# Two transformer blocks with convolution, three attention forms and gated feed-forward layers

A Trainium2 kernel in raw Bass, and a series of changes to it. Each change is traced through the code, then its result is given.

The kernel records one operation list per engine in `Program` and plays each list as that engine's queue, with every cross-engine order carried by semaphore counts held in `Point` objects. Weights stream through four `w_raw` slots loaded from sync; `cut` splits each slot into `w_hi` on scalar and `w_lo` on vector, two slots deep and two units ahead, and tensor multiplies the halves as three products in `three`. `rounds` records a loop body once, and `Point.value` adds the per-round increment to each wait inside it on a point of the same loop. Norms, softmaxes and gates run on scalar and vector between the matmuls, and several SBUF tiles share bytes through nested stacks. The last feed-forward layer hands each finished chunk to `write_out`, which transposes it in PSUM, copies it to SBUF and sends it out from gpsimd.

## The inputs

The reference program's inputs, by name, type and shape:

~~~text
x: float32 [1, 512, 1024]
positions: int32 [1, 512]
norm_mix_w: float32 [1, 1024]
w_in: float32 [1, 1024, 5888]
b_in: float32 [1, 5888]
conv_mix_w: float32 [1, 3, 1024]
w_conv_out: float32 [1, 1024, 1024]
w_attn_out: float32 [1, 512, 1024]
b_attn_out: float32 [1, 1024]
sinks: float32 [1, 8]
w_mix_out: float32 [1, 1024, 1024]
norm_ffn_w: float32 [1, 1024]
w_ffn_up: float32 [1, 1024, 5632]
ffn_conv_w: float32 [1, 3, 2816]
ffn_conv_b: float32 [1, 2816]
w_ffn_down: float32 [1, 2816, 1024]
norm_final_w: float32 [1024]
c_2: float32 [1, 1024]
w_mod_2: float32 [1, 1024, 9216]
b_mod_2: float32 [1, 9216]
g_ffn1_2: float32 [1, 1024]
w1_gate_2: float32 [1, 1024, 2816]
w1_up_2: float32 [1, 1024, 2816]
w1_down_2: float32 [1, 2816, 1024]
g_mix_2: float32 [1, 1024]
w_in_2: float32 [1, 1024, 3080]
b_f_2: float32 [1, 8]
g_q_2: float32 [1, 8, 64]
g_k_2: float32 [1, 8, 64]
w_o_2: float32 [1, 1024, 1024]
g_ffn2_2: float32 [1, 1024]
w2_gate_2: float32 [1, 1024, 2816]
w2_up_2: float32 [1, 1024, 2816]
w2_down_2: float32 [1, 2816, 1024]
~~~

## The kernel

This version passes the check below. Parts that the changes do not touch are left out, as marked.

~~~python
from contextlib import ExitStack, contextmanager
import numpy as np
import concourse.bass as bass
from concourse import mybir
from concourse.alu_op_type import AluOpType as ALU
ACT = mybir.ActivationFunctionType
F32 = mybir.dt.float32
F32R = mybir.dt.float32r
I32 = mybir.dt.int32
AX_X = mybir.AxisListType.X
P = 128
SEQ = 512
TB = SEQ // P
D_MODEL = 1024
KC = D_MODEL // P
HEAD_DIM = 64
D_FF = 2816
FF_TILES = D_FF // P
FF_PARTS = (8, 8, 6)
assert sum(FF_PARTS) == FF_TILES
N_SWA_HEADS = 8
IN1 = dict(cb=0, cc=1024, cx=2048, q=3072, k=3584, v=3712, gc=3840, ga=4864)
IN2 = dict(sq=0, sk=512, sv=1024, fq=1536, fk=2048, fv=2560, ff=3072)
N_FOX = 8
N_MOD = 9
EPS1 = 1e-5
EPS2 = 1e-6
MASKED = -1e30
ROPE_THETA = 10000.0
TWO_PI = 6.283185307179586
PI_A = 6.28125
PI_B = float(np.float32(TWO_PI - PI_A))
ROUND = 12582912.0
RAW_SLOTS = 4
CUT_SLOTS = 2
TRI_BANK = (0, 1, 2, 2)
TRI_COL = (0, 0, 0, 256)
TRI_OFF = (0, 512, 896, 1152)
TRI_N = (512, 384, 256, 128)
TRI = 1280
PACKED = ((0, 0, 512), (1, 512, 384), (2, 896, 384))
class Signal:
    def __init__(self, sem):
        self.sem, self.total, self.body = sem, 0, 0
class Point:
    def __init__(self, signal, base, k, loop, rounds_back=0):
        self.counter, self.base, self.k, self.loop, self.rounds_back = signal, base, k, loop, rounds_back
    def back(self, rounds=1):
        return Point(self.counter, self.base, self.k, self.loop, rounds)
    def value(self, loop, i):
        if self.loop is None:
            return self.base + self.k
        per = self.loop.per.get(self.counter, 0)
        if self.loop is loop:
            assert self.base + self.k > 0
            return self.base + self.k + (i * per if per else 0)
        return self.base + self.k + (self.loop.n - 1 - self.rounds_back) * per
class Loop:
    def __init__(self, n):
        self.n, self.per, self.ops = n, {}, {}
class Program:
    def __init__(self, signals, settled):
        self.settled = settled
        self.queues = {e: [] for e in ("sync", "scalar", "vector", "gpsimd", "tensor")}
        self.signals, self.loop = signals, None
    def _queue(self, eng):
        return self.loop.ops.setdefault(eng, []) if self.loop else self.queues[eng]
    def do(self, eng, fn, signal=None, inc=1):
        self._queue(eng).append(("do", fn, signal, inc))
        return self.mark(signal, inc) if signal else None
    def mark(self, signal, inc):
        if self.loop:
            signal.body += inc
        else:
            signal.total += inc
        return self.now(signal)
    def now(self, signal, offset=0):
        return Point(signal, signal.total, signal.body + offset, self.loop)
    def wait(self, eng, *points):
        for p in points:
            if p is not None:
                self._queue(eng).append(("wait", p))
    @contextmanager
    def rounds(self, n):
        loop = self.loop = Loop(n)
        yield
        self.loop = None
        for s in self.signals:
            if s.body:
                loop.per[s] = s.body
                s.total += n * s.body
                s.body = 0
        for eng, ops in loop.ops.items():
            self.queues[eng].append(("loop", loop, ops))
    def run(self, name, eng):
        held = name in ("sync", "scalar", "gpsimd")
        def play(ops, loop, i):
            run = []
            for op in ops:
                if op[0] == "wait":
                    run.append((op[1].counter.sem, op[1].value(loop, i)))
                    continue
                if held and not all(isinstance(v, int) for _, v in run):
                    run = [(s, v if isinstance(v, int) else eng.to_reg(v)) for s, v in run]
                    eng.wait_ge(self.settled.sem, 16)
                for sem, value in run:
                    eng.wait_ge(sem, value)
                run = []
                if op[0] == "do":
                    ins = op[1](eng, i)
                    if op[2]:
                        ins.then_inc(op[2].sem, op[3])
                else:
                    with eng.Fori(0, op[1].n) as j:
                        play(op[2], op[1], j)
            for sem, value in run:
                eng.wait_ge(sem, value)
        play(self.queues[name], None, None)
def one(t, k):
    return t[:, k, :] if isinstance(k, int) else t[:, bass.ds(k, 1), :].squeeze(1)
def col(t, k):
    return t[:, k:k + 1] if isinstance(k, int) else t[:, bass.ds(k, 1)]
VEC_TILES = (
    (("norm_mix_w", 8), ("b_in", 46), ("conv_mix_w", 24), ("b_attn_out", 8), ("norm_ffn_w", 8),
     ("norm_final_w", 8), ("g_ffn1_2", 8), ("g_mix_2", 8), ("g_ffn2_2", 8)),
    (("ffn_conv_w", 3 * FF_TILES), ("ffn_conv_b", FF_TILES), ("g_q_2", 4), ("g_k_2", 4), ("c_2", 8)),
    (("b_mod_2", N_MOD * KC),),
)
VEC = {}
for _t, _tile in enumerate(VEC_TILES):
    _r = _t * P
    for _name, _n in _tile:
        VEC[_name] = _r
        _r += _n
VEC_ROWS = [sum(n for _, n in tile) for tile in VEC_TILES]
C_IDENT, C_ROT, C_DUP, C_TRIU, C_TRIN, C_HEADS, C_LE, C_GT, C_FREQ = 0, 128, 256, 512, 640, 768, 896, 1024, 1152
N_CONST = C_FREQ + 1
def constants():
    c = np.zeros((P, N_CONST), np.float32)
    p, f = np.arange(P)[:, None], np.arange(P)[None, :]
    half = HEAD_DIM // 2
    c[:, C_IDENT:C_IDENT + P] = p == f
    c[:, C_ROT:C_ROT + P] = np.where(f % HEAD_DIM < half, -1.0 * (p == f + half), 1.0 * (p == f - half))
    for kv in range(2):
        c[:, C_DUP + kv * P:C_DUP + (kv + 1) * P] = p == HEAD_DIM * kv + f % HEAD_DIM
    c[:, C_TRIU:C_TRIU + P] = p <= f
    c[:, C_TRIN:C_TRIN + P] = -1.0 * (p >= f)
    c[:, C_HEADS:C_HEADS + P] = p // HEAD_DIM == f // HEAD_DIM
    c[:, C_LE:C_LE + P] = np.where(f <= p, MASKED, 0.0)
    c[:, C_GT:C_GT + P] = np.where(f > p, MASKED, 0.0)
    c[:, C_FREQ] = np.float32(ROPE_THETA) ** (-(2.0 * (np.arange(P) % half)).astype(np.float32) / HEAD_DIM)
    return c
def two_blocks(nc, d, out):
    ctx = ExitStack()
    with ctx:
        def sb(name, shape, dt=F32, stack=ctx):
            return stack.enter_context(nc.sbuf_tensor(name, shape, dt))
        signals = []
        def signal(name):
            s = Signal(ctx.enter_context(nc.semaphore(name)))
            signals.append(s)
            return s
        w_raw = [sb(f"w_raw{n}", [P, KC, P]) for n in range(RAW_SLOTS)]
        w_hi = [sb(f"w_hi{n}", [P, KC, P], F32R) for n in range(CUT_SLOTS)]
        w_lo = [sb(f"w_lo{n}", [P, KC, P], F32R) for n in range(CUT_SLOTS)]
        x = sb("x", [P, KC, SEQ])
        vec = sb("vec", [P, 3 * P])
# ... lines 168 to 182 left out
        ssum = sb("ssum", [P, SEQ])
        rstd = sb("rstd", [P, SEQ])
        t_a = [sb(f"t_a{n}", [P, SEQ + 2]) for n in range(2)]
        t_b = [sb(f"t_b{n}", [P, SEQ]) for n in range(2)]
        f_col = sb("f_col", [P, TB, N_FOX])
        u_hi = sb("u_hi", [P, KC, SEQ], F32R)
        u_lo = sb("u_lo", [P, KC, SEQ], F32R)
        with ExitStack() as r1:
            fq, fk, fv, sv = (sb(n, [P, KC // 2, SEQ], F32, r1) for n in ("fq", "fk", "fv", "sv"))
        with ExitStack() as r1:
            y_hi = sb("y_hi", [P, KC, SEQ], F32R, r1)
            y_lo = sb("y_lo", [P, KC, SEQ], F32R, r1)
            ctx.push(r1.pop_all())
        with ExitStack() as r2:
            x_in = sb("x_in", [P, TB, D_MODEL], F32, r2)
            vec_rows = sb("vec_rows", [P, 3, P], F32, r2)
        with ExitStack() as r2:
            sb("under_g_conv", [P, KC, SEQ], F32, r2)
            mod_raw = [sb(f"mod_raw{n}", [P, KC, P], F32, r2) for n in range(2)]
        with ExitStack() as r2:
            sq, sk = (sb(n, [P, KC // 2, SEQ], F32, r2) for n in ("sq", "sk"))
            wf_raw = sb("wf_raw", [P, KC, N_FOX], F32, r2)
            wf_hi = sb("wf_hi", [P, KC, N_FOX], F32R, r2)
            wf_lo = sb("wf_lo", [P, KC, N_FOX], F32R, r2)
            nf_hi = sb("nf_hi", [N_FOX, SEQ], F32R, r2)
            nf_lo = sb("nf_lo", [N_FOX, SEQ], F32R, r2)
            f_hi = sb("f_hi", [P, 2, SEQ], F32R, r2)
            f_lo = sb("f_lo", [P, 2, SEQ], F32R, r2)
        with ExitStack() as r2:
            g_conv = sb("g_conv", [P, KC, SEQ], F32, r2)
            q1 = sb("q1", [P, KC // 2, SEQ], F32, r2)
            k1 = sb("k1", [P, 2, SEQ], F32, r2)
            v1 = sb("v1", [P, TB, P], F32, r2)
            bv_row = sb("bv_row", [P, P], F32, r2)
            ctx.push(r2.pop_all())
        with ExitStack() as r3:
            mod_acc = sb("mod_acc", [P, N_MOD * KC, P], F32, r3)
# ... lines 220 to 234 left out
        ps = ctx.enter_context(nc.psum_tensor("ps", [P, 8, SEQ], F32))
        AUX = 7
        act = signal("act_done")
        dve = signal("dve_done")
        pool = signal("pool_done")
        pe = signal("pe_done")
        raw_in = [signal(f"raw_in{n}") for n in range(RAW_SLOTS)]
        hi_cut = signal("hi_cut")
        lo_cut = signal("lo_cut")
        unit_done = signal("unit_done")
        bank_free = [signal(f"bank_free{n}") for n in range(2)]
        x_landed, const_landed, vec_landed = signal("x_landed"), signal("const_landed"), signal("vec_landed")
        pos_landed, row_landed, wf_landed = signal("pos_landed"), signal("row_landed"), signal("wf_landed")
        mod_in = [signal(f"mod_in{n}") for n in range(2)]
        out_written = signal("out_written")
        pr = Program(signals, const_landed)
        do, wait, now = pr.do, pr.wait, pr.now
        S, A, V, G, T = "sync", "scalar", "vector", "gpsimd", "tensor"
        def a_fn(out_, in_, func, bias=0.0, scale=1.0, accum=None, sig=act):
            def fn(e, i):
                o, n, b, s, ac = (f(i) if callable(f) else f for f in (out_, in_, bias, scale, accum))
                kw = {"accum_out": ac} if ac is not None else {}
                return e.activation(o, n, func, bias=b, scale=s, **kw)
            return do(A, fn, sig)
        def v_tt(out_, a, b, op, sig=dve, eng=V):
            def fn(e, i):
                o, p_, q_ = (f(i) if callable(f) else f for f in (out_, a, b))
                return e.tensor_tensor(o, p_, q_, op)
            return do(eng, fn, sig)
        def v_ts(out_, a, s1, op0, s2=None, op1=None, sig=dve, eng=V):
            def fn(e, i):
                o, p_, c1, c2 = (f(i) if callable(f) else f for f in (out_, a, s1, s2))
                return e.tensor_scalar(o, p_, c1, c2, op0, op1) if op1 is not None else e.tensor_scalar(o, p_, c1, None, op0)
            return do(eng, fn, sig)
        def v_stt(out_, a, s, b, op0, op1, sig=dve):
            def fn(e, i):
                o, p_, c, q_ = (f(i) if callable(f) else f for f in (out_, a, s, b))
                return e.scalar_tensor_tensor(out=o, in0=p_, scalar=c, in1=q_, op0=op0, op1=op1)
            return do(V, fn, sig)
        def copy(eng, out_, in_, sig):
            def fn(e, i):
                o, n = (f(i) if callable(f) else f for f in (out_, in_))
                return e.activation(o, n, ACT.Copy) if eng == A else e.tensor_copy(o, n)
            return do(eng, fn, sig)
        def memset(eng, t, v, sig):
            return do(eng, lambda e, i: e.memset(t, v), sig)
        def dma(eng, dst, src, sig):
            def fn(e, i):
                return e.dma_start(dst(i) if callable(dst) else dst, src(i) if callable(src) else src)
            return do(eng, fn, sig, 16)
        def mm(out_, lhsT, rhs, start, stop=True, sig=None, skip=False):
            return do(T, lambda e, i: e.matmul(out_, lhsT, rhs, start=start, stop=stop, skip_group_check=skip), sig)
        def transpose(out_, in_, n, sig=None):
            return do(T, lambda e, i: e.transpose(out_, in_, consts[0:n, C_IDENT:C_IDENT + n]), sig)
        def three(out_, left, right, start, stop, sig=None, skip=False):
            mm(out_, left[0], right[0], start, skip, skip=skip and not start)
            mm(out_, left[0], right[1], False, skip, skip=skip)
            return mm(out_, left[1], right[0], False, stop or skip, sig, skip=skip)
        def vcol(name, k=0):
            return lambda i: col(vec, VEC[name] + (k(i) if callable(k) else k))
        def f32(t):
            return t.bitcast(F32)
        ring = {"u": 0, "lead": CUT_SLOTS}
        def strip(w, column, k0=0, n_k=KC):
            v = w.rearrange("(k p) n -> p k n", p=P)
            def at(i):
                c = column(i) if callable(column) else column
                return v[:, k0:k0 + n_k, c:c + P] if isinstance(c, int) else v[:, k0:k0 + n_k, bass.ds(c, P)]
            return at
        def cut(v):
            slot, c = v % RAW_SLOTS, v % CUT_SLOTS
            wait(A, now(raw_in[slot], 16))
            if v >= CUT_SLOTS:
                wait(A, now(unit_done))
            copy(A, w_hi[c][:, :, :], w_raw[slot][:, :, :], hi_cut)
            wait(V, now(hi_cut))
            v_tt(w_lo[c][:, :, :], w_raw[slot][:, :, :], f32(w_hi[c][:, :, :]), ALU.subtract, lo_cut)
        def unit(src, acts, n_k=KC, k0=0, tokens=False, ready=None, ahead=True, bank=None, part=None):
            u = ring["u"]
            slot, c = u % RAW_SLOTS, u % CUT_SLOTS
            b = u % 2 if bank is None else bank
            if u == 0:
                cut(0)
                cut(1)
            if u >= RAW_SLOTS:
                wait(S, now(lo_cut, 1 - RAW_SLOTS - ring["lead"]))
            dma(S, w_raw[slot][:, 0:n_k, :], src, raw_in[slot])
            wait(T, now(lo_cut, 1 - ring["lead"]))
            if u >= 2:
                wait(T, now(bank_free[u % 2]))
            ready = ready or {}
            last = None
            if not tokens:
                for k in range(n_k):
                    wait(T, ready.get(k))
                    last = three(ps[:, b, :], (w_hi[c][:, k, :], w_lo[c][:, k, :]),
                                 (acts[0][:, k0 + k, :], acts[1][:, k0 + k, :]), k == 0, k == n_k - 1,
                                 unit_done if k == n_k - 1 else None)
            else:
                for k in range(k0, k0 + n_k):
                    wait(T, ready.get(k))
                for tb in range(TB):
                    cols = slice(tb * P, (tb + 1) * P)
                    for k in range(n_k):
                        end = tb == TB - 1 and k == n_k - 1
                        start = k == 0 if part is None else (part == 0 and tb == 0 and k == 0)
                        last = three(ps[:, b, cols], (acts[0][:, k0 + k, cols], acts[1][:, k0 + k, cols]),
                                     (w_hi[c][:, k, :], w_lo[c][:, k, :]), start, k == n_k - 1,
                                     unit_done if end else None, skip=part is not None)
            ring["u"] += 1
            if ahead:
                cut(u + 2)
            else:
                ring["lead"] -= 1
            return b, last
        def rounds(n):
            @contextmanager
            def loop():
                u0 = ring["u"]
                with pr.rounds(n):
                    yield
                body = ring["u"] - u0
                assert body % RAW_SLOTS == 0
                ring["u"] += (n - 1) * body
            return loop()
        def bank(b):
            return ps[:, b, :]
        dma(S, consts[:, :], d["consts"], const_landed)
        x_tok = d["x"][0].rearrange("(t p) n -> p t n", p=P)
        for tb in range(TB):
            dma(S, x_in[:, tb, :], x_tok[:, tb, :], x_landed)
        for t, tile in enumerate(VEC_TILES):
            for name, n in tile:
                r = VEC[name] - t * P
                src = d[name]
                flat = src.rearrange(" ".join("abcd"[:len(src.shape)]) + " -> (" + " ".join("abcd"[:len(src.shape)]) + ")") \
                    if len(src.shape) > 1 else src
                dma(A, vec_rows[r:r + n, t, :], flat.rearrange("(r p) -> r p", p=P), vec_landed)
        pos32 = t_a[0][:, 2:2 + SEQ]
        dma(A, pos32.bitcast(I32), d["positions"].broadcast_to([P, SEQ]), pos_landed)
        dma(A, sink_c[:, :], d["sinks"].broadcast_to([P, N_SWA_HEADS]), row_landed)
        dma(A, bf_c[:, :], d["b_f_2"].broadcast_to([P, N_FOX]), row_landed)
        memset(G, ones[:, :], 1.0, pool)
        ones_set = memset(G, t_a[0][:, 0:2], 0.0, pool)
# ... lines 379 to 396 left out
        for c in range(KC):
# ... lines 398 to 402 left out
            wait(A, t)
            x_ready.append(copy(A, x[:, c, :], bank(b), act))
        def add_square(c, s, x_done, first=False):
            wait(A, x_done)
            wait(A, now(dve))
            sq_done = a_fn(t_b[s][:, :], lambda i: one(x, c(i) if callable(c) else c), ACT.Square)
            wait(V, sq_done)
            wait(V, now(dve))
            if first:
                return copy(V, ssum[:, :], t_b[s][:, :], dve)
            return v_tt(ssum[:, :], ssum[:, :], t_b[s][:, :], ALU.add)
        wait(T, now(vec_landed))
        for t, rows in enumerate(VEC_ROWS):
            tr = transpose(ps[:, 6, t * P:t * P + rows], vec_rows[0:rows, t, :], rows, pe)
        wait(V, tr)
        for t, rows in enumerate(VEC_ROWS):
            vec_done = copy(V, vec[:, t * P:t * P + rows], ps[:, 6, t * P:t * P + rows], dve)
        for c in range(KC):
            ssum_done = add_square(c, c % 2, x_ready[c], first=c == 0)
        wait(A, vec_done)
        silu_c = a_fn(c_act[:, :], vec[:, VEC["c_2"]:VEC["c_2"] + KC], ACT.Silu)
        x_final = [now(act)] * KC
        def root(bank_, eps, sig_ready, n):
            wait(A, sig_ready)
            wait(A, now(dve))
            r = a_fn(rstd[:, :], bank(bank_), ACT.Sqrt, bias=eps_col(eps), scale=1.0 / n)
            wait(V, r)
            return do(V, lambda e, i: e.reciprocal(rstd[:, :], rstd[:, :]), dve)
        eps_at = {EPS1: 0, EPS2: 1}
        memset(G, small[:, 0:1], EPS1, pool)
        eps_set = memset(G, small[:, 1:2], EPS2, pool)
        wait(A, eps_set)
        def eps_col(eps):
            return small[:, eps_at[eps]:eps_at[eps] + 1]
        def norm(gain, shift, eps, sums_done):
            wait(T, sums_done)
            total = mm(bank(AUX), ones[:, :], ssum[:, :], True, True, pe)
            rstd_done = root(AUX, eps, total, D_MODEL)
            wait(A, now(unit_done))
            ready = {}
            pending = []
            def low(c, hi):
                wait(V, hi)
                if shift is None:
                    ready[c] = v_tt(u_lo[:, c, :], t_b[c % 2][:, :], f32(u_hi[:, c, :]), ALU.subtract)
                else:
                    ready[c] = v_stt(u_lo[:, c, :], t_b[c % 2][:, :], shift(c), f32(u_hi[:, c, :]), ALU.add, ALU.subtract)
            wait(V, rstd_done)
            for c in range(KC):
                if len(pending) == 2:
                    low(*pending.pop(0))
                    wait(V, ready[c - 2])
                t = v_stt(t_b[c % 2][:, :], x[:, c, :], gain(c), rstd[:, :], ALU.mult, ALU.mult)
                wait(A, t)
                hi = a_fn(u_hi[:, c, :], t_b[c % 2][:, :], ACT.Identity, bias=shift(c) if shift else 0.0)
                pending.append((c, hi))
            for args in pending:
                low(*args)
# ... lines 461 to 464 left out
        def b_in(section, tile=0):
            base = IN1[section] // P
            return vcol("b_in", (lambda i: base + tile(i)) if callable(tile) else base + tile)
        ang, rnd, cos_t, sin_t = att_a[:, 0:SEQ], att_a[:, SEQ:2 * SEQ], att_b[:, 0:SEQ], att_b[:, SEQ:2 * SEQ]
        wait(V, now(pos_landed))
# ... lines 470 to 492 left out
        bv_in = dma(A, bv_row[:, :], d["b_in"][:, IN1["v"]:IN1["v"] + P].broadcast_to([P, P]), row_landed)
        def rope(dst, raw_done, c):
            wait(T, raw_done)
            wait(T, now(dve))
            r = mm(bank(4 + c % 2), consts[:, C_ROT:C_ROT + P], dst, True, True, pe)
            wait(V, r)
            wait(V, tables_done)
            s = v_tt(t_b[0][:, :], bank(4 + c % 2), sin_t, ALU.mult)
            t = v_tt(t_b[1][:, :], dst, cos_t, ALU.mult)
            wait(V, t)
            r = v_tt(dst, t_b[0][:, :], t_b[1][:, :], ALU.add)
            wait(V, r)
            return r
# ... lines 506 to 525 left out
        SCALE = HEAD_DIM ** -0.5
# ... lines 527 to 546 left out
        W_BANK = (2, 3)
        W_N = 2 * P
        O_BANK = AUX
        def win_scores(n, k_cut):
            wait(T, k_cut)
            for b in range(TB):
                reg = ps[:, W_BANK[b // 2], (b % 2) * W_N:(b % 2 + 1) * W_N]
                ks = slice(max(b - 1, 0) * P, (b + 1) * P)
                mm(reg, ident_r[:, :], (mask_win if b else mask_first)[:, :], True, False)
                own = reg if b else reg[:, P:W_N]
                bs = slice(b * P, (b + 1) * P)
                s = three(own, (q_hi[:, n, bs], q_lo[:, n, bs]), (k_hi[:, ks], k_lo[:, ks]), False, True,
                          pe if b == TB - 1 else None)
            return s
# ... lines 561 to 582 left out
        def win_transpose(probs):
            wait(T, probs)
            for j in range(TB):
                for b in range(j, min(j + 2, TB)):
                    src = att_a[:, b * W_N + (0 if b > j else P):b * W_N + (P if b > j else W_N)]
                    at = (j % 2) * W_N + (b - j) * P
                    t = transpose(ps[:, 4 + j // 2, at:at + P], src, P, pe)
            return t
        def cut_from_banks(pieces, transposed):
            wait(A, transposed)
            for b, at, n in pieces:
                h = copy(A, p_hi[:, at:at + n], ps[:, b, 0:n], act)
                wait(V, h)
                lo = v_tt(p_lo[:, at:at + n], ps[:, b, 0:n], f32(p_hi[:, at:at + n]), ALU.subtract)
            return lo
        def win_values(n, p_cut, v_cut):
            wait(T, p_cut)
            wait(T, v_cut)
            for j in range(TB):
                w = min(2, TB - j) * P
                at = j * W_N
                o = three(ps[:, O_BANK, j * P:j * P + w], (v_hi[:, j, n, :], v_lo[:, j, n, :]),
                          (p_hi[:, at:at + w], p_lo[:, at:at + w]), n == 0 and j == 0, True,
                          pe if j == TB - 1 else None, skip=True)
            return o
        w_sources = (now(dve), now(act), now(bank_free[1]), now(bank_free[0]), k_done, v_done)
        TAP = KC
        def conv(dst, src, w_col, bias=None):
            v_ts(dst, src[:, 2:2 + SEQ], w_col(2), ALU.mult, *(() if bias is None else (bias, ALU.add)))
            wait(V, now(dve))
            v_stt(dst, src[:, 1:1 + SEQ], w_col(1), dst, ALU.mult, ALU.add)
            wait(V, now(dve))
            return v_stt(dst, src[:, 0:SEQ], w_col(0), dst, ALU.mult, ALU.add)
# ... lines 616 to 667 left out
        for c in range(KC // 2):
            if c == 0:
                wait(A, now(pe))
            wait(A, now(act))
            h = copy(A, o_hi[:, c, :], q1[:, c, :], act)
            wait(V, h)
            o_cut = v_tt(o_lo[:, c, :], q1[:, c, :], f32(o_hi[:, c, :]), ALU.subtract)
        y_act = (y_hi, y_lo)
        def chunks_ready(cuts, n):
            return {n - 2: cuts[0], n - 1: cuts[1]} | ({0: cuts[1].back()} if n > 2 else {})
# ... lines 678 to 712 left out
        MOD_ROUNDS = N_MOD * KC // 2
# ... lines 714 to 755 left out
        def clear_ssum():
            wait(V, now(pe))
            memset(V, ssum[:, :], 0.0, dve)
        clear_ssum()
        sums = residual(d["w_mix_out"][0], y_act, chunks_ready(m_cuts, KC), squares=True)
        def ffn(ready, strips, hidden, w_down, gain, after=None):
            t0 = 0
            for n, tiles in enumerate(FF_PARTS):
                h_cut = [None, None]
                with rounds(tiles // 2):
                    for j in range(2):
                        first = None
                        for s in range(2):
                            w, c0 = strips[s]
                            b, done = unit(strip(w, lambda i, j=j, c0=c0, t0=t0: i * (2 * P) + (c0 + (t0 + j) * P)), u_act,
                                           ready=ready if n == 0 and j == 0 and s == 0 else None)
                            first = hidden(s, b, done, j, lambda i, j=j, t0=t0: i * 2 + (t0 + j), first)
                        wait(A, first)
                        h = copy(A, lambda i, j=j: one(y_hi, i * 2 + j), t_b[j][:, :], act)
                        wait(V, h)
                        h_cut[j] = v_tt(lambda i, j=j: one(y_lo, i * 2 + j), t_b[j][:, :],
                                        lambda i, j=j: f32(one(y_hi, i * 2 + j)), ALU.subtract)
                last = n == len(FF_PARTS) - 1
                if last:
                    clear_ssum()
                r = residual(w_down, y_act, chunks_ready(h_cut, tiles), gain, tiles, t0,
                             squares=last and not after, after=after if last else None)
                t0 += tiles
            return r
        def conv_hidden(s, b, done, j, tile, before):
            if s == 0:
# ... lines 787 to 789 left out
                wait(V, t)
                wait(V, now(act))
                cv = conv(t_b[j][:, :], t_a[j], lambda tap: vcol("ffn_conv_w", lambda i: tap * FF_TILES + tile(i)),
                          vcol("ffn_conv_b", tile))
# ... lines 794 to 798 left out
        def glu_hidden(s, b, done, j, tile, before):
            if s == 0:
                wait(A, done)
                wait(A, now(dve))
                return a_fn(t_b[j][:, :], bank(b), ACT.Silu, sig=bank_free[b])
            wait(V, done)
            wait(V, before)
            return v_tt(t_b[j][:, :], t_b[j][:, :], bank(b), ALU.mult, bank_free[b])
# ... lines 807 to 830 left out
        def shift_of(s):
            return lambda c: mod[:, 3 * s * KC + c:3 * s * KC + c + 1]
        def gain_of(s):
            return lambda c: gains[:, s * KC + c:s * KC + c + 1]
        def factor_of(s):
            return lambda c: col(gains, (3 + s) * KC + c) if isinstance(c, int) else col(gains, c + (3 + s) * KC)
# ... lines 837 to 874 left out
        F_BANK, NF = 6, TB * N_FOX
# ... lines 876 to 884 left out
        LN_EXP = "natural_log_exp_and_others"
        do(A, lambda e, i: e.preload_act_table_set(LN_EXP))
        wait(A, fs)
        a_fn(fe, fa, ACT.Abs)
        wait(A, now(act))
        a_fn(fe, fe, ACT.Exp, scale=-1.0)
        wait(A, now(act))
        ln = a_fn(fe, fe, ACT.Ln, bias=1.0)
        wait(V, ln)
# ... lines 894 to 912 left out
        def tri(banks, j):
            return ps[:, banks[TRI_BANK[j]], TRI_COL[j]:TRI_COL[j] + TRI_N[j]]
        def packed(banks):
            return [(banks[b], at, n) for b, at, n in PACKED]
        def tri_values(n, p_cut, v_cut):
            wait(T, p_cut)
            wait(T, v_cut)
            for j in range(TB):
                at = slice(TRI_OFF[j], TRI_OFF[j] + TRI_N[j])
                o = three(ps[:, O_BANK, j * P:SEQ], (v_hi[:, j, n, :], v_lo[:, j, n, :]), (p_hi[:, at], p_lo[:, at]),
                          n == 0 and j == 0, True, pe if j == TB - 1 else None, skip=True)
            return o
        SB_BANKS = (2, 3, 4)
        def sb_scores(n, k_cut):
            wait(T, k_cut)
            for j in range(TB):
                js = slice(j * P, (j + 1) * P)
                s = three(tri(SB_BANKS, j), (k_hi[:, js], k_lo[:, js]), (q_hi[:, n, j * P:SEQ], q_lo[:, n, j * P:SEQ]),
                          j < 3, True, pe if j == TB - 1 else None, skip=j == 3)
            return s
        def sb_keep(scores):
            wait(A, scores)
            for b, at, n in packed(SB_BANKS):
                a_fn(att_a[:, at:at + n], ps[:, b, 0:n], ACT.Abs)
            wait(A, now(act))
            a_fn(att_a[:, :], att_a[:, :], ACT.Exp, scale=-1.0)
            wait(A, now(act))
            ln = a_fn(att_a[:, :], att_a[:, :], ACT.Ln, bias=1.0)
            wait(V, ln)
# ... lines 942 to 952 left out
        def sb_later(p_cut):
            wait(T, p_cut)
            for j in range(TB):
                for t in range(j, TB):
                    dst = tri(SB_BANKS, j)[:, (t - j) * P:]
                    for pp in (p_hi, p_lo):
                        mm(dst, (tri_neg if t == j else ones_neg)[:, :], pp[:, TRI_OFF[t]:TRI_OFF[t] + TRI_N[t]], False, skip=True)
                r = mm(tri(SB_BANKS, j)[:, 0:P], ident_r[:, :], mask_win[:, 0:P], False, sig=pe if j == TB - 1 else None, skip=True)
            return r
        def sb_weights(later):
            wait(A, later)
            for b, at, n in packed(SB_BANKS):
                w = a_fn(att_a[:, at:at + n], ps[:, b, 0:n], ACT.Exp)
            wait(V, w)
            h = copy(V, p_hi[:, :], att_a[:, :], dve)
            wait(V, h)
            return v_tt(p_lo[:, :], att_a[:, :], f32(p_hi[:, :]), ALU.subtract)
        def take_output(o, dst):
            wait(A, o)
            return copy(A, lambda i: one(dst, i), bank(O_BANK), act)
        sb_sources = (sb_ev["q"], sb_ev["k"], sb_ev["v"])
        wait(T, nf_done)
        def head_square(src, c, done):
            wait(A, done)
            wait(A, now(dve))
            return a_fn(t_b[c][:, :], lambda i: one(src, i), ACT.Square)
        def sb_front(s, ev):
            if s == 0:
                ev["kc"], ev["vc"] = stage(lambda i: one(sq, i), lambda i: one(sk, i),
                                           lambda i, n: one(sv, i).rearrange("p (t n) -> p t n", n=P)[:, :, n * HEAD_DIM:(n + 1) * HEAD_DIM],
                                           sb_sources)
            if s == 1:
# ... lines 985 to 989 left out
                tri_values(0, ev["p"], ev["vc"])
                ev["p"] = sb_keep(sb_scores(1, ev["kc"]))
                ev["k2"] = head_square(fk, 1, ev["k"])
        with rounds(4):
            ev = project("f", fq, fk, fv, front=sb_front)
            wait(T, ev["q2"])
            wait(T, ev["k2"])
            for c in range(2):
                s2 = mm(bank(5 + c), consts[:, C_HEADS:C_HEADS + P], t_b[c][:, :], True, True, pe)
            later = sb_later(ev["p"])
            wait(A, s2)
            for c in range(2):
                r = a_fn(t_b[c][:, :], bank(5 + c), ACT.Sqrt, bias=eps_col(EPS2), scale=1.0 / HEAD_DIM)
            do(A, lambda e, i: e.preload_act_table_set(LN_EXP))
            ev["p"] = sb_weights(later)
            o = tri_values(1, ev["p"], ev["vc"])
            take_output(o, sq)
            wait(V, r)
            for c, (dst, g) in enumerate(((fq, "g_q_2"), (fk, "g_k_2"))):
                rc = do(V, lambda e, i, c=c: e.reciprocal(t_b[c][:, :], t_b[c][:, :]), dve)
                wait(V, rc)
                fox_normed = v_stt(lambda i, t=dst: one(t, i), lambda i, t=dst: one(t, i), vcol(g, lambda i: i), t_b[c][:, :],
                                   ALU.mult, ALU.mult)
        FOX_BANKS = ((2, 3, 4), (5, 6, 1))
        fox_sources = (fox_normed, ev["q"], ev["v"], nf_done, f_zero)
        def fox_scores(n, k_cut, f_cut):
            wait(T, k_cut)
            wait(T, f_cut)
            for b in reversed(range(TB)):
                reg, bs, w = tri(FOX_BANKS[n], TB - 1 - b), slice(b * P, (b + 1) * P), (b + 1) * P
                three(reg, (q_hi[:, n, bs], q_lo[:, n, bs]), (k_hi[:, 0:w], k_lo[:, 0:w]), True, False)
                mm(reg, ones_r[:, :], f_hi[:, n, 0:w], False, False)
                mm(reg, ones_r[:, :], f_lo[:, n, 0:w], False, False)
                s = mm(reg[:, b * P:w], ident_r[:, :], mask_win[:, P:2 * P], False, True, pe if b == 0 else None)
            return s
        def fox_softmax(n, scores, buf):
# ... lines 1026 to 1029 left out
            for b in range(TB):
                do(V, lambda e, i, b=b: e.tensor_reduce(mx[:, b:b + 1], tri(FOX_BANKS[n], TB - 1 - b), AX_X, ALU.max), dve)
            wait(V, now(dve))
            v_tt(mx, mx, gate, ALU.add)
# ... lines 1034 to 1036 left out
            for b in range(TB):
                j = TB - 1 - b
                ex = a_fn(buf[:, TRI_OFF[j]:TRI_OFF[j] + TRI_N[j]], tri(FOX_BANKS[n], j), ACT.Exp, bias=nm[:, b:b + 1],
                          accum=den[:, b:b + 1])
            wait(V, ex)
            rc = do(V, lambda e, i: e.reciprocal(den, den), dve)
            wait(V, rc)
            for b in range(TB):
                w = buf[:, TRI_OFF[TB - 1 - b]:TRI_OFF[TB - 1 - b] + TRI_N[TB - 1 - b]]
                r = v_ts(w, w, den[:, b:b + 1], ALU.mult)
            return r
        def fox_transpose(n, probs, buf):
            wait(T, probs)
            for j in range(TB):
                for b in range(j, TB):
                    at = TRI_OFF[TB - 1 - b] + j * P
                    t = transpose(tri(FOX_BANKS[n], j)[:, (b - j) * P:(b - j + 1) * P], buf[:, at:at + P], P, pe)
            return t
        with rounds(4):
            kc, vc = stage(lambda i: one(fq, i), lambda i: one(fk, i),
                           lambda i, n: one(fv, i).rearrange("p (t n) -> p t n", n=P)[:, :, n * HEAD_DIM:(n + 1) * HEAD_DIM],
                           fox_sources)
            for n in range(2):
# ... lines 1060 to 1071 left out
        for c in range(KC):
            src = (sq if c < KC // 2 else fq)[:, c % (KC // 2), :]
            wait(A, fox_out)
            h = copy(A, u_hi[:, c, :], src, act)
            wait(V, h)
            ready[c] = v_tt(u_lo[:, c, :], src, f32(u_hi[:, c, :]), ALU.subtract)
        clear_ssum()
        sums = residual(d["w_o_2"][0], u_act, ready, factor_of(1), squares=True)
        ready = norm(gain_of(2), shift_of(2), EPS2, sums)
        out_tok = out[0].rearrange("(t p) n -> p t n", p=P)
        def write_out(c, done):
            wait(T, done)
            b = 2 + c % 4
            for tb in range(TB):
                t = transpose(ps[:, b, tb * P:(tb + 1) * P], x[:, c, tb * P:(tb + 1) * P], P, pe)
            dst = (sq if c < KC // 2 else sk)[:, c % (KC // 2), :]
            wait(A, t)
            r = copy(A, dst, bank(b), act)
            wait(G, r)
            dma(G, out_tok[:, :, c * P:(c + 1) * P], dst.rearrange("p (t n) -> p t n", n=P), out_written)
        ffn(ready, ((d["w2_gate_2"][0], 0), (d["w2_up_2"][0], 0)), glu_hidden, d["w2_down_2"][0], factor_of(2), after=write_out)
        wait(G, now(out_written))
        with nc.Block() as block:
            block.sync(lambda e: pr.run(S, e))
            block.scalar(lambda e: pr.run(A, e))
            block.vector(lambda e: pr.run(V, e))
            block.gpsimd(lambda e: pr.run(G, e))
            block.tensor(lambda e: pr.run(T, e))
NAMES = ("x", "positions", "norm_mix_w", "w_in", "b_in", "conv_mix_w", "w_conv_out", "w_attn_out", "b_attn_out",
         "sinks", "w_mix_out", "norm_ffn_w", "w_ffn_up", "ffn_conv_w", "ffn_conv_b", "w_ffn_down", "norm_final_w",
         "c_2", "w_mod_2", "b_mod_2", "g_ffn1_2", "w1_gate_2", "w1_up_2", "w1_down_2", "g_mix_2", "w_in_2", "b_f_2",
         "g_q_2", "g_k_2", "w_o_2", "g_ffn2_2", "w2_gate_2", "w2_up_2", "w2_down_2")
def kernel(**inputs):
    import concourse.bacc as bacc
    from concourse.bass_utils import run_bass_kernel_spmd
    nc = bacc.Bacc("TRN2", target_bir_lowering=False, num_devices=1)
    arrays = {name: np.ascontiguousarray(inputs[name]) for name in NAMES} | {"consts": constants()}
    arrays = {"in_" + n: a for n, a in arrays.items()}
    d = {n[3:]: nc.dram_tensor(n, a.shape, mybir.dt.from_np(a.dtype), kind="ExternalInput").ap() for n, a in arrays.items()}
    out = nc.dram_tensor("out", (1, SEQ, D_MODEL), F32, kind="ExternalOutput").ap()
    two_blocks(nc, d, out)
    return run_bass_kernel_spmd(nc, [arrays], core_ids=[0]).results[0]["out"]
~~~

## The check

Each version is built for the chip and then run in the instruction-level simulator with its race detector on. The run must end, and the outputs must be finite and agree with the reference within bounds. A version can fail by a data race (a PSUM bank conflict among them), a semaphore race, a deadlock, NaN or inf, wrong values, a read of memory that it has not written, or a refusal by the build. The simulator fills memory that was never written with NaN and refuses most reads of bytes that still belong to an earlier tile.

## Change 1, to the kernel above

This one passes the check and is taken as given; later changes start from it.

~~~diff
--- before.py
+++ after.py
@@ -44,13 +44,13 @@
         self.sem, self.total, self.body = sem, 0, 0
 class Point:
     def __init__(self, signal, base, k, loop, rounds_back=0):
-        self.counter, self.base, self.k, self.loop, self.rounds_back = signal, base, k, loop, rounds_back
+        self.signal, self.base, self.k, self.loop, self.rounds_back = signal, base, k, loop, rounds_back
     def back(self, rounds=1):
-        return Point(self.counter, self.base, self.k, self.loop, rounds)
+        return Point(self.signal, self.base, self.k, self.loop, rounds)
     def value(self, loop, i):
         if self.loop is None:
             return self.base + self.k
-        per = self.loop.per.get(self.counter, 0)
+        per = self.loop.per.get(self.signal, 0)
         if self.loop is loop:
             assert self.base + self.k > 0
             return self.base + self.k + (i * per if per else 0)
@@ -98,7 +98,7 @@
             run = []
             for op in ops:
                 if op[0] == "wait":
-                    run.append((op[1].counter.sem, op[1].value(loop, i)))
+                    run.append((op[1].signal.sem, op[1].value(loop, i)))
                     continue
                 if held and not all(isinstance(v, int) for _, v in run):
                     run = [(s, v if isinstance(v, int) else eng.to_reg(v)) for s, v in run]
@@ -133,6 +133,7 @@
         VEC[_name] = _r
         _r += _n
 VEC_ROWS = [sum(n for _, n in tile) for tile in VEC_TILES]
+LN_EXP = "natural_log_exp_and_others"
 C_IDENT, C_ROT, C_DUP, C_TRIU, C_TRIN, C_HEADS, C_LE, C_GT, C_FREQ = 0, 128, 256, 512, 640, 768, 896, 1024, 1152
 N_CONST = C_FREQ + 1
 def constants():
@@ -197,7 +198,7 @@
             x_in = sb("x_in", [P, TB, D_MODEL], F32, r2)
             vec_rows = sb("vec_rows", [P, 3, P], F32, r2)
         with ExitStack() as r2:
-            sb("under_g_conv", [P, KC, SEQ], F32, r2)
+            mod_raw_v = [sb(f"mod_raw_v{n}", [P, KC, P], F32, r2) for n in range(2)]
             mod_raw = [sb(f"mod_raw{n}", [P, KC, P], F32, r2) for n in range(2)]
         with ExitStack() as r2:
             sq, sk = (sb(n, [P, KC // 2, SEQ], F32, r2) for n in ("sq", "sk"))
~~~

## Change 2, on top of change 1

~~~diff
--- before.py
+++ after.py
@@ -133,7 +133,6 @@
         VEC[_name] = _r
         _r += _n
 VEC_ROWS = [sum(n for _, n in tile) for tile in VEC_TILES]
-LN_EXP = "natural_log_exp_and_others"
 C_IDENT, C_ROT, C_DUP, C_TRIU, C_TRIN, C_HEADS, C_LE, C_GT, C_FREQ = 0, 128, 256, 512, 640, 768, 896, 1024, 1152
 N_CONST = C_FREQ + 1
 def constants():
@@ -198,7 +197,7 @@
             x_in = sb("x_in", [P, TB, D_MODEL], F32, r2)
             vec_rows = sb("vec_rows", [P, 3, P], F32, r2)
         with ExitStack() as r2:
-            mod_raw_v = [sb(f"mod_raw_v{n}", [P, KC, P], F32, r2) for n in range(2)]
+            sb("under_g_conv", [P, KC, SEQ], F32, r2)
             mod_raw = [sb(f"mod_raw{n}", [P, KC, P], F32, r2) for n in range(2)]
         with ExitStack() as r2:
             sq, sk = (sb(n, [P, KC // 2, SEQ], F32, r2) for n in ("sq", "sk"))
@@ -295,7 +294,7 @@
             return lambda i: col(vec, VEC[name] + (k(i) if callable(k) else k))
         def f32(t):
             return t.bitcast(F32)
-        ring = {"u": 0, "lead": CUT_SLOTS}
+        ring = {"u": 0}
         def strip(w, column, k0=0, n_k=KC):
             v = w.rearrange("(k p) n -> p k n", p=P)
             def at(i):
@@ -318,9 +317,9 @@
                 cut(0)
                 cut(1)
             if u >= RAW_SLOTS:
-                wait(S, now(lo_cut, 1 - RAW_SLOTS - ring["lead"]))
+                wait(S, now(lo_cut, -(RAW_SLOTS + 1)))
             dma(S, w_raw[slot][:, 0:n_k, :], src, raw_in[slot])
-            wait(T, now(lo_cut, 1 - ring["lead"]))
+            wait(T, now(lo_cut, -1))
             if u >= 2:
                 wait(T, now(bank_free[u % 2]))
             ready = ready or {}
@@ -345,8 +344,6 @@
             ring["u"] += 1
             if ahead:
                 cut(u + 2)
-            else:
-                ring["lead"] -= 1
             return b, last
         def rounds(n):
             @contextmanager
~~~

This drops `ring["lead"]`, so that `unit` waits on `lo_cut` at fixed offsets however many cuts run ahead, and it restores `under_g_conv` and removes the module-level `LN_EXP`. Two things are to be checked: whether tensor's wait still covers the unit's own `w_lo` cut after a call with `ahead=False`, and whether sync's wait still covers the last read of the `w_raw` slot it reloads.

Before unit u, cuts 0 to u+1 are queued, so `lo_cut` counts u+2. Then `now(lo_cut, -1)` is u+1, cuts 0 to u, and `now(lo_cut, -(RAW_SLOTS + 1))` is u-3, cuts 0 to u-4. But `cut(u + 2)` needs load u+2, so the last two units, which have no such load, are the `ahead=False` calls. Call the last one L: units L-1 and L both see L+1. Tensor's wait for unit L is L, which leaves out cut L, its own `w_lo`.

Sync's load L comes ahead of cut L and those matmuls, so its fault is met first. It waits for L+1-5 = L-4, which covers cuts 0 to L-5. Slot L % 4 last held load L-4, read by cut L-4, which is not covered. That cut's `raw_in` wait is also sync's only evidence that load L-4 landed. The Trainium skill's page "DMA: Bandwidth & Descriptors" says that one queue does not order two DMAs' writes. Both loads can write the same `w_raw` slot unordered, and the cut can read replaced weights.

Verdict: it fails with a data race.

Result: the version failed with a data race.

~~~text
RaceCondition: Single-core race (core 0)
WRITE(w_raw1) without proper synchronization with prior op WRITE(w_raw1) that updates raw_in1 to 1248, but this WRITE only waited on raw_in1 >= 1232. Both are SDMA packets (numbered per (queue, engine) ring, over the whole run, in the order their producers registered them): prior is packets on HWDGE queue of SP (qSPDynamicHW) engines 0,1,2,3,4,5,6,7,8,9,10,11,12,13,14,15 (#315 on engine 0); current is packets on HWDGE queue of SP (qSPDynamicHW) engines 0,1,2,3,4,5,6,7,8,9,10,11,12,13,14,15 (#319 on engine 0): same ring (engine 0), but no packet from #315 up to (not including) #319 carries DMB  [cut]
[cut]
~~~

## Change 3, on top of change 1

~~~diff
--- before.py
+++ after.py
@@ -133,7 +133,6 @@
         VEC[_name] = _r
         _r += _n
 VEC_ROWS = [sum(n for _, n in tile) for tile in VEC_TILES]
-LN_EXP = "natural_log_exp_and_others"
 C_IDENT, C_ROT, C_DUP, C_TRIU, C_TRIN, C_HEADS, C_LE, C_GT, C_FREQ = 0, 128, 256, 512, 640, 768, 896, 1024, 1152
 N_CONST = C_FREQ + 1
 def constants():
@@ -198,7 +197,7 @@
             x_in = sb("x_in", [P, TB, D_MODEL], F32, r2)
             vec_rows = sb("vec_rows", [P, 3, P], F32, r2)
         with ExitStack() as r2:
-            mod_raw_v = [sb(f"mod_raw_v{n}", [P, KC, P], F32, r2) for n in range(2)]
+            sb("under_g_conv", [P, KC, SEQ], F32, r2)
             mod_raw = [sb(f"mod_raw{n}", [P, KC, P], F32, r2) for n in range(2)]
         with ExitStack() as r2:
             sq, sk = (sb(n, [P, KC // 2, SEQ], F32, r2) for n in ("sq", "sk"))
@@ -1000,15 +999,15 @@
             later = sb_later(ev["p"])
             wait(A, s2)
             for c in range(2):
-                r = a_fn(t_b[c][:, :], bank(5 + c), ACT.Sqrt, bias=eps_col(EPS2), scale=1.0 / HEAD_DIM)
-            do(A, lambda e, i: e.preload_act_table_set(LN_EXP))
+                a_fn(t_b[c][:, :], bank(5 + c), ACT.Ln, bias=eps_col(EPS2), scale=1.0 / HEAD_DIM)
+            wait(A, now(act))
+            for c in range(2):
+                r = a_fn(t_b[c][:, :], t_b[c][:, :], ACT.Exp, scale=-0.5)
             ev["p"] = sb_weights(later)
             o = tri_values(1, ev["p"], ev["vc"])
             take_output(o, sq)
             wait(V, r)
             for c, (dst, g) in enumerate(((fq, "g_q_2"), (fk, "g_k_2"))):
-                rc = do(V, lambda e, i, c=c: e.reciprocal(t_b[c][:, :], t_b[c][:, :]), dve)
-                wait(V, rc)
                 fox_normed = v_stt(lambda i, t=dst: one(t, i), lambda i, t=dst: one(t, i), vcol(g, lambda i: i), t_b[c][:, :],
                                    ALU.mult, ALU.mult)
         FOX_BANKS = ((2, 3, 4), (5, 6, 1))
~~~

This computes the head norm's inverse root in the `sb_front` loop as `Ln` then `Exp` on scalar, dropping the `Sqrt`, the table preload and the vector reciprocals, and restores `under_g_conv`. Two things are to be checked: whether a table set holding both functions is active at each activation in every round, and whether each reader of `t_b[c]` waits for the write it needs.

Ahead of the loop stands `do(A, lambda e, i: e.preload_act_table_set(LN_EXP))`, with `LN_EXP` still bound inside `two_blocks`. The Trainium skill's page "ScalarE: Activation LUTs" says that `natural_log_exp_and_others` holds both exp and ln, and that the compiler back end puts a load before every activation that needs one. Each `Ln` and `Exp` therefore has its table in every round, whatever activation ran between.

`wait(A, s2)` covers both head-sum matmuls, which complete in order, so tensor has read `t_b[0]` and `t_b[1]` before `Ln` overwrites them. `wait(A, now(act))` covers both `Ln` writes before `Exp` reads them in place. `r` is the second `Exp` on a FIFO engine, so `wait(V, r)` covers both tiles for the two `v_stt` reads. Those raise `dve_done`, and `head_square` in the next round does `wait(A, now(dve))` before it rewrites `t_b[c]`.

exp(-0.5 ln v) equals the reciprocal of the root, and v is positive through `EPS2`. The placeholder gives `mod_raw` the addresses of the kernel at the top.

Verdict: it passes the check.

Result: the version passed the check.

## Change 4, on top of change 1

~~~diff
--- before.py
+++ after.py
@@ -133,7 +133,6 @@
         VEC[_name] = _r
         _r += _n
 VEC_ROWS = [sum(n for _, n in tile) for tile in VEC_TILES]
-LN_EXP = "natural_log_exp_and_others"
 C_IDENT, C_ROT, C_DUP, C_TRIU, C_TRIN, C_HEADS, C_LE, C_GT, C_FREQ = 0, 128, 256, 512, 640, 768, 896, 1024, 1152
 N_CONST = C_FREQ + 1
 def constants():
@@ -198,7 +197,7 @@
             x_in = sb("x_in", [P, TB, D_MODEL], F32, r2)
             vec_rows = sb("vec_rows", [P, 3, P], F32, r2)
         with ExitStack() as r2:
-            mod_raw_v = [sb(f"mod_raw_v{n}", [P, KC, P], F32, r2) for n in range(2)]
+            sb("under_g_conv", [P, KC, SEQ], F32, r2)
             mod_raw = [sb(f"mod_raw{n}", [P, KC, P], F32, r2) for n in range(2)]
         with ExitStack() as r2:
             sq, sk = (sb(n, [P, KC // 2, SEQ], F32, r2) for n in ("sq", "sk"))
@@ -247,6 +246,8 @@
         x_landed, const_landed, vec_landed = signal("x_landed"), signal("const_landed"), signal("vec_landed")
         pos_landed, row_landed, wf_landed = signal("pos_landed"), signal("row_landed"), signal("wf_landed")
         mod_in = [signal(f"mod_in{n}") for n in range(2)]
+        mod_in_v = [signal(f"mod_in_v{n}") for n in range(2)]
+        mod_taken_v = [signal(f"mod_taken_v{n}") for n in range(2)]
         out_written = signal("out_written")
         pr = Program(signals, const_landed)
         do, wait, now = pr.do, pr.wait, pr.now
@@ -424,11 +425,12 @@
         silu_c = a_fn(c_act[:, :], vec[:, VEC["c_2"]:VEC["c_2"] + KC], ACT.Silu)
         x_final = [now(act)] * KC
         def root(bank_, eps, sig_ready, n):
+            do(A, lambda e, i: e.preload_act_table_set(LN_EXP))
             wait(A, sig_ready)
             wait(A, now(dve))
-            r = a_fn(rstd[:, :], bank(bank_), ACT.Sqrt, bias=eps_col(eps), scale=1.0 / n)
-            wait(V, r)
-            return do(V, lambda e, i: e.reciprocal(rstd[:, :], rstd[:, :]), dve)
+            r = a_fn(rstd[:, :], bank(bank_), ACT.Ln, bias=eps_col(eps), scale=1.0 / n)
+            wait(A, r)
+            return a_fn(rstd[:, :], rstd[:, :], ACT.Exp, scale=-0.5)
         eps_at = {EPS1: 0, EPS2: 1}
         memset(G, small[:, 0:1], EPS1, pool)
         eps_set = memset(G, small[:, 1:2], EPS2, pool)
~~~

This makes `root` compute `rstd` as `Ln` then `Exp` on scalar after a table preload, removes the module-level `LN_EXP`, restores `under_g_conv` and adds four unused semaphores. Two things are to be checked: whether the name `LN_EXP` is bound when the preload lambda in `root` runs, and whether every reader of `rstd` waits on the `act_done` point that `root` now returns.

`two_blocks` itself assigns `LN_EXP = "natural_log_exp_and_others"`, further down than `root`. The lambda in `root` therefore closes over that local, not over a module name. `do` only appends the lambda to scalar's queue; `pr.run` calls it inside `nc.Block()`, after all of `two_blocks` has been traced. The name is bound by then, and the set it names holds both functions that follow.

In `root`, `wait(A, now(dve))` comes before `Ln` writes `rstd`, so the previous norm's `v_stt` reads, which raise `dve_done`, are finished. `wait(A, r)` separates `Ln` from the `Exp` that reads `rstd` in place. `root` returns the `Exp` point on `act_done`; `norm` keeps it as `rstd_done` and does `wait(V, rstd_done)` before its first `v_stt` on `rstd`. exp(-0.5 ln v) is the inverse root, with v positive through the epsilon bias.

The 22 printed signals become 26, and the four new ones have no increments or waits. The placeholder gives `mod_raw` the addresses of the kernel at the top.

Verdict: it passes the check.

Result: the version passed the check.
